# A change to a kernel

A Trainium2 kernel in raw Bass. Each change is traced through the code before it is run; then its result is given, and at the end why.

## The inputs

From the reference program:

~~~python
D_MODEL = 2048
BATCH = 1
SEQ = 256
DEPTH = 1
GLA_HEADS = 4
GLA_DK = (D_MODEL // 2) // GLA_HEADS
GLA_DV = D_MODEL // GLA_HEADS
GLA_GATE_RANK = 16
GLA_GATE_NORMALIZER = 16.0
GLA_CHUNK = 64
MLA_HEADS = 16
MLA_Q_RANK = D_MODEL // 4
MLA_KV_RANK = 512
MLA_NOPE = 128
MLA_ROPE = 64
MLA_V = 128
ROPE_THETA = 10000.0
Q_BLOCK = 128
FFN_HIDDEN = ((8 * D_MODEL // 3 + 255) // 256) * 256
NORM_EPS = 1e-6
N_MOD = 6
IN_WIDTHS = (GLA_HEADS * GLA_DK, GLA_HEADS * GLA_DK, GLA_HEADS * GLA_DV, GLA_HEADS * GLA_DV,
             GLA_GATE_RANK, MLA_Q_RANK, MLA_KV_RANK, MLA_ROPE, D_MODEL, D_MODEL)
IN_TOTAL = sum(IN_WIDTHS)
DEPTH_2 = 2
HEAD_DIM = 128
RET_HEADS = 6
RET_W = RET_HEADS * HEAD_DIM
RET_CHUNK = 128
DIFF_HEADS = 4
DIFF_QK = HEAD_DIM // 2
DIFF_W = DIFF_HEADS * HEAD_DIM
LRU_W = 768
LRU_BLOCKS = 8
LRU_BW = LRU_W // LRU_BLOCKS
CONV_W = 4
LRU_C = 8.0
D_MIX = RET_W + DIFF_W + LRU_W
D_IN = sum(SPLIT_SIZES)
EPS = 1e-6
_drawn_inputs = setup_inputs
def setup_inputs(seed=0):
    out = dict(first_inputs(seed))
    for name, value in second_inputs(seed + 1).items():
        if name != "x":
            out[name + "_2"] = value
    return out
def setup_inputs(seed=0):
    import zlib
    import numpy as np
    out = dict(_drawn_inputs(seed))
    spreads = {}
    factors = {'norm_mix_g': 5.543,
     'gla_onorm_g': 8.0,
     'mla_q_norm_g': 8.0,
     'mla_kv_norm_g': 8.0,
     'norm_ffn_g': 4.69,
     'lru_ba_2': 49.81,
     'lru_bx_2': 25.188}
    for name, (base, spread) in spreads.items():
        noise = np.random.default_rng([zlib.crc32(name.encode()), seed]).standard_normal(out[name].shape)
        drawn = base * np.exp(spread * noise) if base else spread * noise
        out[name] = __import__('jax').numpy.asarray(drawn.astype(out[name].dtype))
    for name, factor in factors.items():
        out[name] = (out[name] * factor).astype(out[name].dtype)
    return out
~~~

## The kernel

This version passes the check below. Parts that the changes do not touch are left out, as marked.

~~~python
import math
from contextlib import ExitStack
import numpy as np
import concourse.bass as bass
from concourse import mybir
F32 = mybir.dt.float32
F32R = mybir.dt.float32r
I32 = mybir.dt.int32
ACT = mybir.ActivationFunctionType
ALU = mybir.AluOpType
AX_X = mybir.AxisListType.X
P = 128
S = 256
D = 2048
KD = D // P
EPS = 1e-6
IN1 = 11344
FH = 5632
IN2 = 6656
NEG = -1e30
C_ID = 0
C_ONE = 128
C_MB = 256
C_RM = 640
C_INVF = 1024
C_GINV = 1152
C_GI = 1164
C_EPS = 1176
C_UNIT = 1177
C_HALF = 1178
NCST = 1180
NLVL = 9
NMASK = 8
INV_TWO_PI = 1.0 / (2.0 * math.pi)
MAGIC = 12582912.0
PI_F = 3.1415925
def two_pi_parts():
    parts, rest = [], 2.0 * math.pi
    for _ in range(3):
        e = math.floor(math.log2(rest)) - 8
        p = math.floor(rest / 2.0 ** e) * 2.0 ** e
        parts.append(p)
        rest -= p
    return parts + [rest]
# ... lines 45 to 83 left out
class Queue:
    def __init__(self, sem):
        self.sem, self.items, self.count, self.met = sem, [], 0, {}
    def unmet(self, after):
        need = {}
# ... lines 89 to 100 left out
    def __call__(self, f, *after, inc=True):
        self.items.append((self.unmet(after), f, (self.sem, 1) if inc else None))
        if inc:
            self.count += 1
            return (self.sem, self.count)
        return None
    def dma(self, f, sem, *after):
        self.items.append((self.unmet(after), f, (sem, 16)))
    def now(self):
        return (self.sem, self.count)
    def emit(self, eng):
        for waits, f, inc in self.items:
            for sem, v in waits:
                eng.wait_ge(sem, v)
            ins = f(eng)
            if inc:
                ins.then_inc(*inc)
class Counted:
    def __init__(self, sem):
        self.sem, self.count = sem, 0
    def add(self, q, f, *after):
        self.count += 16
        q.dma(f, self.sem, *after)
        return (self.sem, self.count)
    def token(self):
        return (self.sem, self.count)
class Banks:
    def __init__(self, aps):
        self.aps, self.free, self.held, self.n = aps, [[] for _ in aps], [False] * len(aps), 0
    def get(self):
        i = self.n % len(self.aps)
        assert not self.held[i]
        self.n += 1
        self.held[i] = True
        return i, self.aps[i], self.free[i]
    def put(self, i, *toks):
        self.held[i] = False
        self.free[i] = list(toks)
def kernel_body(nc, I, CST, LVL, MSK, out, dbg=None):
    with ExitStack() as ctx:
        program(nc, ctx, I, CST, LVL, MSK, out, dbg)
def program(nc, ctx, I, CST, LVL, MSK, out, dbg):
    def sem(name):
        return ctx.enter_context(nc.semaphore(name))
    pe, act, dve, pool, sp = (Queue(sem(f"q_{n}")) for n in ("pe", "act", "dve", "pool", "sp"))
    base = (nc.sbuf_base + 63) // 64 * 64
    limit = nc.sbuf_usable_end
    used = [0]
    def at(name, off, shape, dt=F32):
        size = 4
        for s in shape:
            size *= s
        assert off % 32 == 0 and base + off + size <= limit, (name, off, size, limit - base)
        return nc.alloc_sbuf_tensor_at(name, [P] + list(shape), dt, offset=base + off)
    def take(name, shape, dt=F32):
        n = 4
        for s in shape:
            n *= s
        off = used[0]
        used[0] = (off + n + 31) // 32 * 32
        return at(name, off, shape, dt)
    KB = 1024
    NRAW, NW = 5, 4
    RAW = take("raw", [NRAW, 2, 512])
    WHI = take("whi", [NW, 2, 512], F32R)
    WLO = take("wlo", [NW, 2, 512], F32R)
    RAW_FIRST = at("raw_first", NRAW * 4 * KB, [2 * NW, 2, 512])
    h_off = used[0]
    HH = take("hh", [KD, S], F32R)
    HL = take("hl", [KD, S], F32R)
    x_off = used[0]
    X = take("xs", [2, D])
# ... lines 173 to 178 left out
    COS = take("cosv", [2, 128])
    SIN = take("sinv", [2, 128])
    stat = take("stat", [832])
    wk2 = used[0]
    acc = take("acc", [2, 2, 512])
    brow = take("brow", [512])
    wk = used[0]
    def w1(name, kb, shape, dt=F32):
        return at(name, wk + int(kb * KB), shape, dt)
    def w2(name, kb, shape, dt=F32):
        return at(name, wk2 + int(kb * KB), shape, dt)
    if dbg is not None:
        print("work memory, KB:", (limit - base - wk) / KB, (limit - base - wk2) / KB)
    gp = [ctx.enter_context(nc.psum_tensor(f"gp{i}", [P, 512], F32)) for i in range(4)]
    tp = Banks([ctx.enter_context(nc.psum_tensor(f"tp{i}", [P, 512], F32)) for i in range(4)])
    gp_free = [[], []]
    nstat = [0]
    def scol(n):
        a = nstat[0]
        nstat[0] += n
        assert nstat[0] <= 832
        return stat[:, a:a + n]
    ident = cst[:, C_ID:C_ID + P]
    ones = cst[:, C_ONE:C_ONE + P]
    epsc = cst[:, C_EPS:C_EPS + 1]
    unit = cst[:, C_UNIT:C_UNIT + 1]
    def everything():
        return [q.now() for q in (pe, act, dve, pool)]
    def mm(o, l, r, start, stop, *after, inc=False, skip=False):
        return pe(lambda e: e.matmul(o, l, r, start=start, stop=stop, skip_group_check=skip), *after, inc=inc)
    def tr(o, i, n, *after, inc=False):
        return pe(lambda e: e.transpose(o, i, ident[0:n, 0:n]), *after, inc=inc)
    def a_fn(o, i, fn, *after, scale=1.0, bias=None, accum=None):
        kw = {"scale": scale}
        if bias is not None:
            kw["bias"] = bias
        if accum is not None:
            kw["accum_out"] = accum
        return act(lambda e: e.activation(o, i, fn, **kw), *after)
    def a_copy(o, i, *after, scale=None):
        if scale is None:
            return a_fn(o, i, ACT.Copy, *after)
        return a_fn(o, i, ACT.Identity, *after, scale=scale)
    def tt(o, a, b, op, *after):
        return dve(lambda e: e.tensor_tensor(o, a, b, op), *after)
    def ts(o, i, s1, s2, op0, op1, *after):
        if s2 is None:
            return dve(lambda e: e.tensor_scalar(o, i, s1, None, op0), *after)
        return dve(lambda e: e.tensor_scalar(o, i, s1, s2, op0, op1), *after)
    def stt(o, a, s, b, op0, op1, *after):
        return dve(lambda e: e.scalar_tensor_tensor(out=o, in0=a, scalar=s, in1=b, op0=op0, op1=op1), *after)
    def split(hi, lo, src, scale, *after):
        a = a_copy(hi, src, *after, scale=scale)
        if scale is None:
            d = tt(lo, src, hi.bitcast(F32), ALU.subtract, a, *after)
        else:
            d = stt(lo, src, scale, hi.bitcast(F32), ALU.mult, ALU.subtract, a, *after)
        return [a, d]
    def split_bank(parts, *after):
        a = [a_copy(hi, src, *after, scale=scale) for hi, lo, src, scale in parts]
        return a + [stt(lo, src, scale, hi.bitcast(F32), ALU.mult, ALU.subtract, a, *after) for hi, lo, src, scale in parts]
    def rsqrt(dst, ss, n, *after):
        d = ts(dst, ss, 1.0 / n, EPS, ALU.mult, ALU.add, *after)
        return pool(lambda e: e.tensor_tensor(dst, dst, cst[:, C_HALF:C_HALF + 2][:, 0:dst.shape[1]], ALU.pow), d, first)
    def dump(name, ap, *toks):
        if dbg is not None and name in dbg:
            dbg_c.add(sp, lambda e: e.dma_start(dbg[name], ap), *toks)
    c_first = Counted(sem("d_first"))
    c_x = Counted(sem("d_x"))
    c_lvl = Counted(sem("d_lvl"))
    c_gk = Counted(sem("d_gk"))
    c_wa = Counted(sem("d_wa"))
    c_row = Counted(sem("d_row"))
    c_xr = [Counted(sem(f"d_xr{i}")) for i in range(2)]
    c_out = Counted(sem("d_out"))
    c_gb = Counted(sem("d_gb"))
    dbg_c = Counted(sem("d_dbg"))
    x_rows = I["x"].rearrange("o (t p) d -> p (o t) d", p=P)
    rows1 = w1("rows1", 0, [P])
# ... lines 258 to 260 left out
    G_MIX, G_FFN, G_ON, G_QN, G_KVN, G_PRE, G_SUB, G_FIN = 0, 16, 32, 36, 40, 44, 76, 78
    NR1 = 94
    R_CW, R_CB, R_BA, R_BX, R_LAM = 0, 48, 60, 72, 84
    NR2 = 96
    def row_load(rows, r0, ap, n):
        src = ap.rearrange("(r p) -> r p", p=P)
        c_first.add(sp, lambda e: e.dma_start(rows[r0:r0 + n, :], src))
    crow = w1("crow", 20, [P])
    c_c = Counted(sem("d_c"))
    c_c.add(act, lambda e: e.dma_start(crow[0:16, :], I["c"][0].rearrange("(r p) -> r p", p=P)))
    c_c.add(act, lambda e: e.dma_start(cst[:, C_ID:C_ID + P], CST[:, C_ID:C_ID + P]))
    NFIRST = NRAW + 2 * NW
    raw_sem = [Counted(sem(f"d_raw{i}")) for i in range(NFIRST)]
    chunks = []
    st = {"dma": 0, "prep": 0, "w": 0}
# ... lines 276 to 278 left out
    def raw_slot(n):
        return n % NFIRST if chunks[n]["first"] else n % NRAW
    def raw_at(s, kn=2):
        buf = RAW[:, s, :, :] if s < NRAW else RAW_FIRST[:, s - NRAW, :, :]
        return buf if kn == 2 else buf.rearrange("p a b -> p (a b)").rearrange("p (k n) -> p k n", k=kn)
    def do_dma(n):
        c = chunks[n]
        s = raw_slot(n)
        c["raw"] = s
        for dst, src in c["src"]:
            o = raw_at(s, c["kn"])[:, :, dst]
            raw_sem[s].add(sp, lambda e, o=o, src=src: e.dma_start(o, src), raw_free[s])
        c["here"] = raw_sem[s].token()
        raw_last[s] = n
    def do_prep(n):
        c = chunks[n]
        if c["kind"] == "ada":
            (ada_first_unit if c["job"]["b"] < 8 else ada_unit)(c["job"], c["ci"])
            return
        w, s, N = st["w"] % NW, c["raw"], c["N"]
        st["w"] += 1
        c["w"] = w
        a = a_copy(WHI[:, w, :, 0:N], RAW[:, s, :, 0:N], c["here"], w_free[w])
        d = tt(WLO[:, w, :, 0:N], RAW[:, s, :, 0:N], WHI[:, w, :, 0:N].bitcast(F32), ALU.subtract, a, c["here"], w_free[w])
        c["ready"] = [a, d]
        raw_free[s] = [a, d]
    LOOK = 3
    def run_ahead(n):
        while st["prep"] < min(n + LOOK + 1, len(chunks)):
            while st["dma"] < len(chunks) and raw_last[raw_slot(st["dma"])] < st["prep"]:
                if st["dma"] == 4:
                    first_loads()
                do_dma(st["dma"])
                st["dma"] += 1
            do_prep(st["prep"])
            st["prep"] += 1
    side = []
    def launch(gen):
        side.append(gen)
        return gen
    def step():
        for g in list(side):
            if next(g, "end") == "end":
                side.remove(g)
    def drain(*gens):
        for g in gens:
            while g in side:
                step()
    jobs = []
    counters = {"g": 0}
    def gemm(name, wsrc, K, N, stat_of, evac, pre=None, order=None, turned=False, kn=2):
        order = order or tuple(range(0, K, kn))
        job = {"turned": turned, "kn": kn,"name": name, "N": N, "K": K, "stat": stat_of, "evac": evac, "pre": pre, "kind": "gemm", "chunks": [], "order": order}
        for k in order:
            job["chunks"].append({"kind": "w", "kn": kn, "first": False, "N": N * kn // 2, "src": wsrc(k)})
        jobs.append(job)
    def cols(ap, k, c0, n, kn=2):
        return ap[k * P:(k + kn) * P, c0:c0 + n].rearrange("(k p) n -> p k n", p=P)
    def wcols(ap, c0, n, k0=0, kn=2):
        return lambda k: [(slice(0, n), cols(ap, k0 + k, c0, n, kn))]
    def ada(b):
        w = I["ada_w"][0]
        job = {"kind": "ada", "b": b, "chunks": []}
        for k in range(0, KD, 2):
            job["chunks"].append({"kind": "ada", "kn": 2, "first": b < 8, "N": 512, "src": [(slice(0, 512), cols(w, k, b * 512, 512))]})
        return job
# ... lines 345 to 375 left out
    def gc(r, n=1):
        return gcol[:, r:r + n]
    def gr(r, n=1):
        return gcol[:, NR1 + r:NR1 + r + n]
# ... lines 380 to 403 left out
    def tables():
# ... lines 405 to 413 left out
        yield
        for part in two_pi_parts():
            d = stt(ang[:, :, :], nrnd[:, :, :], -part, ang[:, :, :], ALU.mult, ALU.add, d)
        d = ts(ang[:, :, :], ang[:, :, :], PI_F, -PI_F, ALU.min, ALU.max, d)
        a1 = a_fn(SIN[:, :, :], ang[:, :, :], ACT.Sin, d)
        a2 = a_fn(nrnd[:, :, :], ang[:, :, :], ACT.Sin, d, scale=0.5)
        for _ in range(3):
            yield
        d = stt(COS[:, :, :], nrnd[:, :, :], -2.0, nrnd[:, :, :], ALU.mult, ALU.mult, a2)
        d = ts(COS[:, :, :], COS[:, :, :], 1.0, None, ALU.add, None, d)
        tok["rope"] = [a1, d]
        yield
        for l in range(2):
            lam_init = 0.8 - 0.6 * math.exp(-0.3 * l)
            junk = w1(f"junk{l}", 57 + l, [2, 64])
            ds = []
            for n in range(2):
                ds.append(dve(lambda e, n=n, l=l, junk=junk: e.tensor_tensor_reduce(
                    out=junk[:, n, :], in0=lamv[:, l, 2 * n, :], in1=lamv[:, l, 2 * n + 1, :], scale=1.0, scalar=0.0,
                    op0=ALU.mult, op1=ALU.add, accum_out=lamc[:, l, n:n + 1]), first))
            a = a_fn(lamc[:, l, 2:4], lamc[:, l, 0:2], ACT.Exp, ds)
            yield
            yield
            d = tt(lamc[:, l, 4:5], lamc[:, l, 3:4], lamc[:, l, 2:3], ALU.subtract, a)
            yield
            d = ts(lamc[:, l, 5:6], lamc[:, l, 4:5], -lam_init, None, ALU.add, None, d)
            d = ts(lamc[:, l, 6:7], gc(G_SUB + l), 1.0 - lam_init, None, ALU.mult, None, d, gains)
            tok[f"lam{l}"] = [d]
            yield
        a = a_fn(clam[:, 0, :], gr(R_LAM, 12), ACT.Abs, gains)
        a = a_fn(clam[:, 0, :], clam[:, 0, :], ACT.Exp, a, scale=-1.0)
        a = a_fn(clam[:, 0, :], clam[:, 0, :], ACT.Ln, a, bias=unit)
        yield
        yield
        yield
        d = stt(clam[:, 1, :], gr(R_LAM, 12), 0.0, clam[:, 0, :], ALU.min, ALU.subtract, a)
        d1 = ts(clam[:, 2, :], clam[:, 1, :], -8.0, None, ALU.mult, None, d)
        d2 = ts(clam[:, 0, :], clam[:, 1, :], 8.0, None, ALU.mult, None, d)
        tok["clam"] = [d1, d2]
        tok["tables"] = everything()
    launch(start())
    acc_free = [[], []]
    row_free = [[]]
    GM = w1("gm", 16, [D])
    GF = w1("gf", 48, [D])
    def ada_block(job):
        b = job["b"]
        v, jb = b // 4, b % 4
        s = job["seq"] % 2
        yield
        i, bk, fr = tp.get()
        if v in (2, 5):
            mm(bk[:, :], ones, acc[:, s, 0, :], True, False, job["tok"], first, fr)
            mm(bk[:, :], ones, acc[:, s, 1, :], False, False)
            t = mm(bk[:, :], ones[0:1, :], brow[0:1, :], False, True, job["row"], inc=True)
            dst = GM if v == 2 else GF
            a = a_copy(dst[:, jb * 512:(jb + 1) * 512], bk[:, :], t, tok["mla_ok" if v == 2 else "ffn_ok"])
            tok.setdefault(f"gate{v}", []).append(a)
        else:
            for n in range(4):
                mm(bk[:, n:n + 1], acc[:, s, 0, n * P:(n + 1) * P], ones[:, 0:1], True, False, job["tok"], first, fr)
                mm(bk[:, n:n + 1], acc[:, s, 1, n * P:(n + 1) * P], ones[:, 0:1], False, False)
                t = mm(bk[:, n:n + 1], brow[0:1, n * P:(n + 1) * P], ones[0:1, 0:1], False, True, job["row"], inc=True)
            kt = slice(4 * jb, 4 * jb + 4)
            if v in (0, 3):
                a = a_copy(modc[:, 0 if v == 0 else 2, kt], bk[:, 0:4], t)
            else:
                g = gcol[:, (G_MIX if v == 1 else G_FFN) + 4 * jb:(G_MIX if v == 1 else G_FFN) + 4 * jb + 4]
                a = stt(modc[:, 1 if v == 1 else 3, kt], bk[:, 0:4], 1.0, g, ALU.add, ALU.mult, t, gains)
            tok.setdefault(f"mod{v}_{jb}", []).append(a)
        tp.put(i, a)
        acc_free[s] = [t]
        row_free[0] = [t]
        if v == 0:
            launch(first_norm(jb))
    ada_gens = []
    AROW = w1("arow", 36, [2, 512])
    def ada_first_block(job):
        b = job["b"]
        v, jb = b // 4, b % 4
        s = job["seq"] % 2
        row = gp[2 + s][0:1, :]
        mm(row, ones[:, 0:1], acc[:, s, 0, :], False, False, job["acc"], first)
        t = mm(row, ones[0:1, 0:1], brow[0:1, :], False, True, job["row"], inc=True)
        acc_free[s] = row_free[0] = [t]
        a = a_copy(AROW[0:1, s, :], row, t, arow_free[s])
        row_bank_free[s] = [a]
        gp_free[1] = row_bank_free
        yield
        yield
        i, cb, fr = tp.get()
        for n in range(4):
            t = tr(cb[:, n:n + 1], AROW[0:1, s, n * P:(n + 1) * P], 1, a, fr, inc=(n == 3))
        kt = slice(4 * jb, 4 * jb + 4)
        if v == 0:
            a = a_copy(modc[:, 0, kt], cb[:, 0:4], t)
        else:
            a = stt(modc[:, 1, kt], cb[:, 0:4], 1.0, gc(G_MIX + 4 * jb, 4), ALU.add, ALU.mult, t, gains)
        tok[f"mod{v}_{jb}"] = [a]
        tp.put(i, a)
        arow_free[s] = [t]
        if v == 0:
            launch(first_norm(jb))
    row_bank_free = [[], []]
    arow_free = [[], []]
    def ada_first_unit(job, ci):
        c = job["chunks"][ci]
        b = job["b"]
        if ci == 0:
            job["seq"] = len(ada_gens)
            drain(*ada_gens[-2:-1])
            row = I["ada_b"][:, b * 512:(b + 1) * 512]
            job["row"] = c_row.add(pool, lambda e: e.dma_start(brow[0:1, :], row), row_free[0])
        s, k = job["seq"] % 2, 2 * ci
        src, col = raw_at(c["raw"]), cact[:, 0, :]
        if ci == 0:
            d = ts(acc[:, s, 0, :], src[:, 0, :], col[:, k:k + 1], None, ALU.mult, None, c["here"], t_c, acc_free[s])
        else:
            d = stt(acc[:, s, 0, :], src[:, 0, :], col[:, k:k + 1], acc[:, s, 0, :], ALU.mult, ALU.add, c["here"], job["acc"])
        job["acc"] = [d]
        if ci % 4 == 3:
            t = stt(acc[:, s, 0, :], src[:, 1, :], col[:, k + 1:k + 2], acc[:, s, 0, :], ALU.mult, ALU.add, c["here"], d)
            job["acc"] = [t]
        else:
            t = mm(gp[2 + s][0:1, :], col[:, k + 1:k + 2], src[:, 1, :], ci == 0, False, c["here"], t_c, row_bank_free[s], inc=True)
        raw_free[c["raw"]] = [d, t]
        if c["raw"] >= NRAW:
            w_free[(c["raw"] - NRAW) % NW] += [d, t]
        if ci == len(job["chunks"]) - 1:
            g = ada_first_block(job)
            next(g)
            ada_gens.append(launch(g))
    def ada_unit(job, ci):
        c = job["chunks"][ci]
        b = job["b"]
        if ci == 0:
            job["seq"] = len(ada_gens)
            drain(*ada_gens[-1:])
        s = job["seq"] % 2
        if ci == 0:
            row = I["ada_b"][:, b * 512:(b + 1) * 512]
            job["row"] = c_row.add(pool, lambda e: e.dma_start(brow[0:1, :], row), row_free[0])
            job["tok"] = [None, None]
        for kk in range(2):
            k = 2 * ci + kk
            src = RAW[:, c["raw"], kk, :]
            if ci == 0:
                job["tok"][kk] = ts(acc[:, s, kk, :], src, cact[:, 0, k:k + 1], None, ALU.mult, None, c["here"], t_c, acc_free[s])
            else:
                job["tok"][kk] = stt(acc[:, s, kk, :], src, cact[:, 0, k:k + 1], acc[:, s, kk, :], ALU.mult, ALU.add, c["here"],
                                     job["tok"][kk])
        raw_free[c["raw"]] = list(job["tok"])
        if ci == len(job["chunks"]) - 1:
            ada_gens.append(launch(ada_block(job)))
    def gemm_unit(job, ci):
        c = job["chunks"][ci]
        N = job["N"]
        if ci == 0:
            if job["pre"]:
                job["pre"]()
            job["g"] = counters["g"] % 2
            counters["g"] += 1
        g = job["g"]
        K = job["K"]
        w = c["w"]
        for k in job["order"][ci:ci + 3]:
            for kk in range(job["kn"]):
                job["stat"](k + kk)
        if job["turned"]:
            kn = job["kn"]
            wh, wl = (b[:, w, :, :] if kn == 2 else b[:, w, :, :].rearrange("p a b -> p (a b)").rearrange("p (k n) -> p k n", k=kn)
                      for b in (WHI, WLO))
            banks = []
            for n, c0 in enumerate(range(0, N, P)):
                banks.append(gp[2 * g + n][0:min(P, N - c0), 0:S])
            for kk in range(kn):
                k = job["order"][ci] + kk
                hh, hl, need = job["stat"](k)
                for n, o in enumerate(banks):
                    fs = slice(n * P, n * P + o.shape[0])
                    mm(o, wh[:, kk, fs], hh, k == 0, False, need, c["ready"], gp_free[g])
                    mm(o, wl[:, kk, fs], hh, False, False)
                    last = mm(o, wh[:, kk, fs], hl, False, k == K - 1, inc=(kk == kn - 1 and n == len(banks) - 1))
        else:
            banks = [gp[2 * g][:, 0:N], gp[2 * g + 1][:, 0:N]]
            for kk in range(2):
                k = 2 * ci + kk
                hh, hl, need = job["stat"](job["order"][ci] + kk)
                for t, o in enumerate(banks):
                    tk = slice(t * P, (t + 1) * P)
                    mm(o, hh[:, tk], WHI[:, w, kk, 0:N], k == 0, False, need, c["ready"], gp_free[g])
                    mm(o, hh[:, tk], WLO[:, w, kk, 0:N], False, False)
                    last = mm(o, hl[:, tk], WHI[:, w, kk, 0:N], False, k == K - 1, inc=(kk == 1 and t == 1))
        w_free[w] = [last]
        if ci == len(job["chunks"]) - 1:
            gp_free[g] = job["evac"](banks, last)
    h_tok = [None] * KD
    hraw = w1("hraw", 60, [2, 2, S])
    hraw_free = [[], []]
    def first_norm(j):
        need = [xn, tok[f"mod0_{j}"], tok[f"mod1_{j}"]]
        yield from norm_T(X, modc[:, 1, :], modc[:, 0, :], need, hraw, hraw_free, [], range(4 * j, 4 * j + 4, 2))
        if j == 3:
            tok["h_done"] = everything()
            lvl_loads()
            launch(tables())
    def norm_T(src, a_col, b_col, need, hr, hr_free, free, ks):
        for k in ks:
            i, bk, fr = tp.get()
            for n in range(2):
                for t in range(2):
                    t_ = tr(bk[:, (2 * n + t) * P:(2 * n + t + 1) * P], src[:, t, (k + n) * P:(k + n + 1) * P], P,
                            need, fr, inc=(n == 1 and t == 1))
            tok["turned"] = t_
            if b_col is None:
                r = split_bank([(HH[:, k + n, :], HL[:, k + n, :], bk[:, n * S:(n + 1) * S], a_col[:, k + n:k + n + 1]) for n in range(2)],
                               t_, need, free)
                tp.put(i, r)
            else:
                s = (k // 2) % 2
                ds = [a_fn(hr[:, s, n, :], bk[:, n * S:(n + 1) * S], ACT.Identity, t_, need, hr_free[s], scale=a_col[:, k + n:k + n + 1],
                           bias=b_col[:, k + n:k + n + 1]) for n in range(2)]
                tp.put(i, ds)
                r = split(HH[:, k:k + 2, :], HL[:, k:k + 2, :], hr[:, s, :, :], None, ds, free)
                hr_free[s] = r
            h_tok[k] = h_tok[k + 1] = r
            yield
    def Hs(k):
        while h_tok[k] is None:
            step()
        return HH[:, k, :], HL[:, k, :], h_tok[k]
    w_in = I["w_in"][0]
    o_q, o_k, o_v, o_g = 0, 1024, 2048, 4096
    o_gk, o_cq, o_ckv, o_kr, o_ga, o_gb = 6144, 6160, 6672, 7184, 7248, 9296
    LOGA = w1("loga", 0, [2, 1024])
    QT = w1("qt", 8, [8, S])
    KT = w1("kt", 16, [8, S])
    FF = w1("ff", 24, [4, S])
    QF = w1("qf", 28, [4, S])
    KF = w1("kf", 32, [4, S])
    AT = w1("at", 36, [3, 4, P])
    LV = w1("lv", 42, [NLVL, P])
    MK = w1("mk", 46.5, [NMASK, P], I32)
    GKR = w1("gkr", 50.5, [2, 64])
    PGT = w1("pgt", 51, [S])
    KRF = w1("krf", 52, [S])
    SG = w1("sg", 53, [2, D])
    GKW = w1("gkw", 53, [1024])
    STG = [w1(f"stg{i}", 69 + 4 * i, [2, 512]) for i in range(2)]
    KRT = w1("krt", 80.5, [S])
    KRS = w1("krs", 78, [2, 2, 64])
    V = at("v", x_off, [2, D])
    OGH = w1("ogh", 0, [KD, S], F32R)
    OGL = w1("ogl", 16, [KD, S], F32R)
    stg_free = [[], []]
    nstg = [0]
    def stage(ps, t, scale=None, fn=ACT.Copy):
        s = nstg[0] % 2
        nstg[0] += 1
        N = ps[0].shape[1]
        r = [a_copy(STG[s][:, n, 0:N], ps[n], t, stg_free[s], scale=None if scale is None else scale[:, n:n + 1]) for n in range(2)]
        return s, r
    first_w = []
    def lvl_loads():
        need = tok["h_done"]
        c_lvl.add(pool, lambda e: e.dma_start(LV[:, :, :], LVL.rearrange("p (l t) -> p l t", l=NLVL)), need)
        c_lvl.add(pool, lambda e: e.dma_start(MK[:, :, :], MSK.rearrange("p (l t) -> p l t", l=NMASK)), need)
        c_gk.add(pool, lambda e: e.dma_start(GKW[64:80, :], I["gla_gk_w"][0]), need)
        c_gk.add(pool, lambda e: e.dma_start(GKW[80:81, :], I["gla_gk_b"]), need)
    def ev_gk(ps, t):
        d = dve(lambda e: e.memset(PGT[64:96, :], 1.0), tok["h_done"])
        r = [a_copy(PGT[64:80, :], ps[0][64:80, :], t, d), a_copy(KRF[0:64, :], ps[0][0:64, :], t, tok["h_done"])]
        gens["gk"] = launch(gk_gen(*r))
        return r
    gens = {}
    def gk_gen(pgt, krf):
        yield
        rr = []
        for t in range(2):
            for n in range(2):
                i, bk, fr = tp.get()
                t1 = mm(bk[:, :], PGT[64:81, t * P:(t + 1) * P], GKW[64:81, n * 512:(n + 1) * 512], True, True, pgt, c_gk.token(), fr, inc=True)
                la = LOGA[:, t, n * 512:(n + 1) * 512]
                a = a_fn(la, bk[:, :], ACT.Abs, t1, tok["h_done"])
                a = a_fn(la, la, ACT.Exp, a, scale=-1.0)
                a = a_fn(la, la, ACT.Ln, a, bias=unit)
                d = stt(la, bk[:, :], 0.0, la, ALU.min, ALU.subtract, a)
                tp.put(i, d)
                rr.append(d)
            yield
        tok["loga"] = rr
        tok["gkw_free"] = [t1]
        i, bk, fr = tp.get()
        for t in range(2):
            t1 = tr(bk[:, t * 64:(t + 1) * 64], KRF[0:64, t * P:(t + 1) * P], 64, krf, fr, inc=(t == 1))
        a = a_copy(GKR[:, :, :], bk[:, 0:P].rearrange("p (a b) -> p a b", a=2), t1, tok["h_done"])
        tp.put(i, a)
        while "rope" not in tok:
            yield
        c_, s_ = COS[:, :, 0:32], SIN[:, :, 0:32]
        k1, k2 = GKR[:, :, 0:32], GKR[:, :, 32:64]
        d1 = tt(KRS[:, :, 0, 0:32], k1, c_, ALU.mult, a, tok["rope"], tok["h_done"])
        d2 = tt(KRS[:, :, 0, 32:64], k2, c_, ALU.mult)
        d3 = tt(KRS[:, :, 1, 0:32], k2, s_, ALU.mult)
        d4 = tt(KRS[:, :, 1, 32:64], k1, s_, ALU.mult)
        d5 = tt(KRS[:, :, 0, 0:32], KRS[:, :, 0, 0:32], KRS[:, :, 1, 0:32], ALU.subtract, d1, d3)
# ... lines 720 to 728 left out
    def ev_T(dst, f0, key):
        def ev(ps, t):
            r = [a_copy(dst[:, f0 + n, :], ps[n], t, tok["h_done"]) for n in range(2)]
            tok.setdefault(key, []).extend(r)
            return r
        return ev
    def ev_v(j):
        def ev(ps, t):
            r = [a_copy(V[:, n, j * 512:(j + 1) * 512], ps[n], t, tok["h_done"]) for n in range(2)]
            tok.setdefault("v", []).extend(r)
            return r
        return ev
    def gkw_done():
        while "gkw_free" not in tok:
            step()
        return tok["gkw_free"]
    def ev_g(j):
        def ev(ps, t):
            r = [a_fn(SG[:, n, j * 512:(j + 1) * 512], ps[n], ACT.Silu, t, tok["tables"], gkw_done()) for n in range(2)]
            tok.setdefault("sg", []).extend(r)
            return r
        return ev
# ... lines 751 to 860 left out
    LATS = {n: (w1(f"l{n}h", 36 + 8 * j, [4, S], F32R), w1(f"l{n}l", 40 + 8 * j, [4, S], F32R)) for j, n in enumerate(("q", "k"))}
    def ev_lat(name, gain):
        def ev(ps, t):
# ... lines 864 to 871 left out
            def gen():
# ... lines 873 to 886 left out
                stg_free[s] = [t1]
            gens["lat" + name] = launch(gen())
            return r
        return ev
    M = at("m", x_off, [4, 2, 512])
    SGA = STG
    def ev_ga(j):
        def ev(ps, t):
            s = nstg[0] % 2
            nstg[0] += 1
            r = [a_fn(STG[s][:, n, :], ps[n], ACT.Sigmoid, t, stg_free[s]) for n in range(2)]
            tok["sga"] = (s, r)
            return r
        return ev
    def ev_ygla(j):
        def ev(ps, t):
            s, r = tok["sga"]
            ds = [tt(M[:, j, n, :], ps[n], STG[s][:, n, :], ALU.mult, t, r, tok["v_free"]) for n in range(2)]
            stg_free[s] = ds
            tok.setdefault("m", []).extend(ds)
            if j == 3:
                tok["ogfree"] = [t]
            return ds
        return ev
    def og_stat(k):
        return OGH[:, k, :], OGL[:, k, :], tok["og"][k // 2 * 2]
    def lat_stat(name):
        def f(k):
            return LATS[name][0][:, k, :], LATS[name][1][:, k, :], tok["lat" + name][k // 2 * 2]
        return f
    OTA = (w1("otah", 0, [8, S], F32R), w1("otal", 8, [8, S], F32R))
    OTB = (at("otbh", h_off, [8, S], F32R), at("otbl", h_off + 8 * KB, [8, S], F32R))
    QSS = [w1("qs0", 24, [2, 2, 192]), w1("qs1", 81.5, [2, 2, 192])]
    RR = w1("rr", 27, [2, 2, 64])
    RB = w1("rb", 28, [2, 2, 64])
    QNT = w1("qnt", 29, [2, S])
    QRT = w1("qrt", 31, [S])
    KNT = w1("knt", 32, [2, S])
    SX = [w1("sx0", 34, [384]), w1("sx1", 68, [384])]
    SGB = w1("sgb", 52, [4, 2, 512])
    KV = [w1(f"kv{i}", 69.5 + 4 * i, [2, 2, 256]) for i in range(2)]
    PT = [w1(f"pt{i}", 77.5 + 1.5 * i, [384]) for i in range(2)]
    qs_free, kv_free, pair_free, sx_free, pt_free = [[], []], [[], []], [[]], [[], []], [[], []]
    def ev_q(p):
        def ev(ps, t):
            r = [a_copy(QSS[p % 2][:, n, :, :], ps[n].rearrange("p (a b) -> p a b", a=2), t, qs_free[p % 2], tok["mla_ok"]) for n in range(2)]
            tok["qs"] = r
            return r
        return ev
    def ev_kv(p):
        def ev(ps, t):
            s = p % 2
            r = [a_copy(KV[s][:, n, :, :], ps[n].rearrange("p (a b) -> p a b", a=2), t, kv_free[s], tok["mla_ok"]) for n in range(2)]
            gens[f"pair{p}"] = launch(pair_gen(p, tok["qs"], r))
            return r
        return ev
    MSCALE = float(192) ** -0.5
    def softmax_rows(bk, t1, sx, sxf, scale):
        d = tt(sx[:, :], bk[:, 0:384], cst[:, C_MB:C_MB + 384], ALU.add, t1, sxf)
        mx, nm, sm, rc = scol(2), scol(2), scol(2), scol(2)
        cut = [slice(0, P), slice(P, 384)]
        m = [dve(lambda e, n=n: e.tensor_reduce(mx[:, n:n + 1], sx[:, cut[n]], AX_X, ALU.max), d) for n in range(2)]
        d1 = ts(nm, mx, -scale, None, ALU.mult, None, m)
        a = [a_fn(sx[:, cut[n]], sx[:, cut[n]], ACT.Exp, d, d1, bias=nm[:, n:n + 1], scale=scale, accum=sm[:, n:n + 1]) for n in range(2)]
        r = dve(lambda e: e.reciprocal(rc, sm), a)
        return d, a, r, rc, cut
# ... lines 953 to 1032 left out
    def ot_stat(k):
        o = OTA if k < 8 else OTB
        while k // 2 not in tok.get("ot", {}):
            step()
        return o[0][:, k % 8, :], o[1][:, k % 8, :], tok["ot"][k // 2]
    def ev_gb(j):
        def ev(ps, t):
            r = [a_fn(SGB[:, j, n, :], ps[n], ACT.Sigmoid, t, tok["sg_free"]) for n in range(2)]
            tok.setdefault("sgb", []).append(r)
            if j == 3:
                tok["h_free"] = [t]
            return r
        return ev
    MT = [(w1("mtah", 24, [8, S], F32R), w1("mtal", 36, [8, S], F32R)), (w1("mtbh", 68, [8, S], F32R), w1("mtbl", 44, [8, S], F32R))]
    def ev_ymla(j):
        def ev(ps, t):
# ... lines 1049 to 1054 left out
            def gen():
                yield
                for h in range(2):
# ... lines 1058 to 1069 left out
                    yield
            gens[f"mt{j}"] = launch(gen())
            return ds
        return ev
    def mt_stat(k):
        o = MT[k // 8]
        while k // 2 * 2 not in tok.get("mt", {}):
            step()
        return o[0][:, k % 8, :], o[1][:, k % 8, :], tok["mt"][k // 2 * 2]
    XR = [w1(f"xr{i}", 56 + 4 * i, [2, 512]) for i in range(2)]
    XJ = w1("xj", 76, [512])
# ... lines 1081 to 1084 left out
    def ev_xo(j):
        def ev(ps, t):
            s = j % 2
            lt = c_xr[s].add(pool, lambda e: e.dma_start(XR[s][:, :, :], x_cols[:, :, j, :]), xr_free[s], tok["sgb_free"])
            ds = []
            for n in range(2):
# ... lines 1091 to 1097 left out
            if j == 3:
                h_tok[:] = [None] * KD
                launch(ffn_norm())
            return ds
        return ev
    def row_norm(xss_, need):
        ss, rs = scol(2), scol(2)
        ds = [dve(lambda e, n=n: e.reduce_sum(ss[:, n:n + 1], xss_[:, 4 * n:4 * n + 4], AX_X), need) for n in range(2)]
        return rs, rsqrt(rs, ss, D, ds)
    XN = w1("xn", 0, [2, D])
    GFB = w1("gfb", 76, [D])
    XQ = w1("xq", 68, [2, 512])
    AH = w1("ah", 0, [24, S], F32R)
    AL = w1("al", 24, [24, S], F32R)
    SL = [w1(f"sl{i}", 56 + 4 * i, [2, S]) for i in range(2)]
    hraw2 = w1("hraw2", 64, [2, 2, S])
    def ffn_norm():
# ... lines 1115 to 1119 left out
        def scale(j):
            cj = slice(j * 512, (j + 1) * 512)
            need.append([ts(XN[:, t, cj], X[:, t, cj], rs[:, t:t + 1], None, ALU.mult, None, a, tok["x2"], free) for t in range(2)])
# ... lines 1123 to 1130 left out
        tok["xn_free"] = [tok["turned"]]
        tok["gfb"] = c_gb.add(pool, lambda e: e.dma_start(GFB[:, :], I["final_norm_g"].partition_broadcast(P)), tok["ffn_ok"])
    f_cnt = [0]
    def ev_fg(ps, t):
        s = f_cnt[0] % 2
        f_cnt[0] += 1
        r = [a_fn(SL[s][:, n, :], ps[n], ACT.Silu, t, sl_free[s], tok["ffn_ok"]) for n in range(2)]
        tok["sl"] = (s, r)
        return r
    sl_free = [[], []]
    a_tok = {}
    def ev_fu(k0):
        def ev(ps, t):
            s, r = tok["sl"]
            ds = [tt(SL[s][:, n, :], SL[s][:, n, :], ps[n], ALU.mult, t, r) for n in range(2)]
            a_tok[k0] = sl_free[s] = split(AH[:, k0:k0 + 2, :], AL[:, k0:k0 + 2, :], SL[s][:, :, :], None, ds, tok["a_free"], tok["xn_free"])
            return ds
        return ev
    def a_stat(k):
        while k // 2 * 2 not in a_tok:
            step()
        return AH[:, k, :], AL[:, k, :], a_tok[k // 2 * 2]
    def later_T(gen):
        yield
        yield from gen
    x3j = w1("x3j", 64, [512])
    def ev_dn(half, j):
        def ev(ps, t):
# ... lines 1159 to 1172 left out
            if half == 1:
                if j == 0:
                    h_tok[:] = [None] * KD
                launch(later_T(norm_T(X, cact[:, 1, :], None, [tok["x3"][-2:], d_fp], None, None, tok["h_read"], range(4 * j, 4 * j + 4, 2))))
                if j == 3:
                    launch(layer_first())
            return ds
        return ev
    YD = w1("yd", 72, [2, 512])
# ... lines 1182 to 1190 left out
    def pre_v():
        gens["gla"] = launch(gla_gen())
    for j in range(4):
        gemm("v", wcols(w_in, o_v + 512 * j, 512), KD, 512, Hs, ev_v(j), pre=pre_v if j == 0 else None)
# ... lines 1195 to 1198 left out
    def pre_ygla():
        drain(gens["gla"])
# ... lines 1201 to 1204 left out
    def pre_q0():
        drain(gens["latq"], gens["latk"])
        tok["mla_ok"] = everything()
# ... lines 1208 to 1217 left out
    def pre_wout():
        tok["sgb_free"] = everything()
# ... lines 1220 to 1229 left out
    MXH = w2("mxh", 0, [KD, S], F32R)
    MXL = w2("mxl", 16, [KD, S], F32R)
    LXT = w2("lxt", 32, [6, 260])
    XC = w2("xc", 38.25, [6, S])
    LA = w2("la", 44.25, [3, S])
    LI = w2("li", 47.25, [3, S])
    DQT = w2("dqt", 32, [4, S])
    DKT = w2("dkt", 44.25, [4, S])
    DV = w2("dv", 48.25, [2, 512])
    DG = w2("dg", 52.25, [2, 512])
    WA = w2("wa", 56.25, [2, 14, P])
    RQT = w2("rqt", 56.25, [6, S])
    RKT = w2("rkt", 62.25, [6, S])
    RAT = [w2("rat0", 68.25, [384]), w2("rat1", 90.25, [384])]
    DSX = [w2(f"dsx{i}", 91.75 + 1.5 * i, [384]) for i in range(2)]
    DPT = w2("dpt", 94.75, [384])
    RV = w2("rv", 70.25, [2, 768])
    RG = w2("rg", 76.25, [2, 768])
    ST2 = [w2(f"st2{i}", 82.25 + 4 * i, [2, 512]) for i in range(2)]
    Y = w2("y", 32, [2, D])
    GP = w2("gpost", 56.25, [D])
    YJ = w2("yj", 70.25, [512])
# ... lines 1252 to 1262 left out
    def post_norm_start(l):
        free = everything()
        z = pool(lambda e: e.memset(WA[:, :, :, :], 0.0), free)
        for w, name in enumerate(("lru_wa_2", "lru_wx_2")):
            for n, r0, r1, c0, c1, pr, pc, pair in pieces:
                slot = pairs.index(pair)
                src = I[name][l, n:n + 5:4, r0:r1, c0:c1].rearrange("b r c -> r b c")
                dst = WA[pr:pr + r1 - r0, w, slot:slot + 8:7, pc:pc + c1 - c0]
                c_wa.add(pool, lambda e, dst=dst, src=src: e.dma_start(dst, src), z)
        tok["wa"] = [c_wa.token(), z]
    def layer_first():
        while any(x is None for x in h_tok):
# ... lines 1275 to 1306 left out
    def stage2(ps, t, fn=None):
        s = nst2[0] % 2
        nst2[0] += 1
        drain(st2_owner[s])
        N = ps[0].shape[1]
        r = [a_fn(ST2[s][:, n, 0:N], ps[n], fn or ACT.Identity, t, st2_free[s], tok["rs_tok"], scale=tok["rs"][:, n:n + 1]) for n in range(2)]
        return s, r
    def after(*names):
        for n in names:
            while n not in lay or lay[n] in side:
                yield
    def ev_lx(l, half):
        def ev(ps, t):
            layer_ready(l)
            s, r = stage2(ps, t)
            def gen():
# ... lines 1323 to 1342 left out
                if half == 1:
                    lay["lru"] = launch(lru_gen(l))
            st2_owner[s] = lay[f"lx{half}"] = launch(gen())
            return r
        return ev
    def lru_gen(l):
        for hb in range(2):
# ... lines 1350 to 1353 left out
            sg = []
            for w, (dst, row) in enumerate(((r_, R_BA), (LI[:, :, :], R_BX))):
                for m in range(3):
                    i, bk, fr = tp.get()
# ... lines 1358 to 1361 left out
                    a = a_fn(dst[:, m, :], bk[:, 0:S], ACT.Sigmoid, t1, xc, tok["l_ok"], lay.get("li_free"),
                             bias=gr(row + 6 * l + m0 + m))
                    tp.put(i, a)
                    sg.append(a)
# ... lines 1366 to 1388 left out
    def ev_lg(l, half):
        def ev(ps, t):
            layer_ready(l)
            s, r = stage2(ps, t, ACT.Silu)
            def gen():
                yield
                yield from after("lru")
                for m in range(3):
                    mt = 3 * half + m
                    i, bk, fr = tp.get()
                    for q in range(2):
                        t1 = tr(bk[:, q * P:(q + 1) * P], ST2[s][:, q, m * P:(m + 1) * P], P, r, fr, inc=(q == 1))
                    d = tt(XC[:, mt, :], XC[:, mt, :], bk[:, 0:S], ALU.mult, t1, tok["lruh"][half])
                    tp.put(i, d)
                    tok["mx"][10 + mt] = split(MXH[:, 10 + mt, :], MXL[:, 10 + mt, :], XC[:, mt, :], None, d, tok["l_ok"])
                st2_free[s] = [t1]
            st2_owner[s] = lay[f"lg{half}"] = launch(gen())
            return r
        return ev
# ... lines 1408 to 1421 left out
    RSCR = w2("rscr", 90.25, [2, 0 + 1]) if False else None
    def ev_rope(l, dst, f0, nt, nh, hd, tab, key, name, wait_for):
        def ev(ps, t):
            layer_ready(l)
            s, r = stage2(ps, t)
            def gen():
# ... lines 1428 to 1446 left out
                st2_free[s] = [t1]
            st2_owner[s] = lay[name] = launch(gen())
            return r
        return ev
    def layer_ready(l):
        while tok.get("layer") != l:
            step()
    def ev_keep(l, dst, c0, key, fn, wait_for=()):
        def ev(ps, t):
            layer_ready(l)
            for w in wait_for:
                while w not in lay or lay[w] in side:
                    step()
            need = [tok[w + "_done"] for w in wait_for]
            N = ps[0].shape[1]
            r = [a_fn(dst[:, n, c0:c0 + N], ps[n], fn, t, tok["l_ok"], need, tok["rs_tok"], scale=tok["rs"][:, n:n + 1]) for n in range(2)]
            tok[key].extend(r)
            return r
        return ev
    def ret_gen(l, which):
# ... lines 1467 to 1508 left out
        if lay.get("retdone0") and lay.get("retdone1"):
            tok["gp"] = c_gb.add(pool, lambda e: e.dma_start(GP[:, :], I["post_norm_g_2"][l].partition_broadcast(P)), everything())
    def diff_gen(l):
        yield from after("dq", "dk")
# ... lines 1513 to 1566 left out
    def mx_stat(k):
        while k not in tok["mx"]:
            step()
        return MXH[:, k, :], MXL[:, k, :], tok["mx"][k]
    def ev_y(l, j):
        def ev(ps, t):
# ... lines 1573 to 1582 left out
            if j == 3:
                h_tok[:] = [None] * KD
                launch(layer_end(l))
            return r
        return ev
# ... lines 1588 to 1591 left out
        def add(j):
            cj = slice(j * 512, (j + 1) * 512)
            xt.append([stt(X[:, n, cj], Y[:, n, cj], rs[:, n:n + 1], X[:, n, cj], ALU.mult, ALU.add, a, lay["y"], tok["x"]) for n in range(2)])
# ... lines 1595 to 1616 left out
    for l in range(2):
        W = I["w_in_2"][l]
        def start_ret(l=l):
            for which in range(2):
                lay[f"ret{which}"] = launch(ret_gen(l, which))
        def start_diff(l=l):
            lay["diff"] = launch(diff_gen(l))
        def proj(name, j, n, ev, pre=None):
            gemm(name, wcols(W, OFF2[name] + n * j, n), KD, n, Hs, ev, pre=pre)
# ... lines 1626 to 1641 left out
        def pre_out():
            tok["h_read"] = [pe.now()]
# ... lines 1644 to 1648 left out
    for job in jobs:
# ... lines 1650 to 1656 left out
    for n, (job, ci) in enumerate(units):
# ... lines 1658 to 1666 left out
    for job, ci in merged:
        job["chunks"][ci].update(job=job, ci=ci)
        chunks.append(job["chunks"][ci])
    for n, (job, ci) in enumerate(merged):
# ... lines 1671 to 1679 left out
    def _(e):
        for waits, f, inc in sp.items:
            for s_, v in waits:
                e.wait_ge(s_, v)
            if f:
                f(e).then_inc(*inc)
    @block.tensor
    def _(e):
        pe.emit(e)
    @block.scalar
    def _(e):
        act.emit(e)
    @block.vector
    def _(e):
        dve.emit(e)
    @block.gpsimd
    def _(e):
        pool.emit(e)
_INS = ["x", "c", "positions", "ada_w", "ada_b", "norm_mix_g", "w_in", "gla_gk_w", "gla_gk_b", "gla_onorm_g", "gla_wo",
        "mla_q_norm_g", "mla_wuq", "mla_kv_norm_g", "mla_wukv", "mla_wo", "w_out", "norm_ffn_g", "ffn_w_in", "ffn_w_down",
# ... lines 1700 to 1702 left out
def kernel(**inputs):
# ... lines 1704 to 1709 left out
    for name in _INS:
        a = _np.ascontiguousarray(inputs[name])
        arrays[f"in_{name}_dram"] = a
        args[name] = nc.dram_tensor(f"in_{name}_dram", a.shape, _mybir.dt.from_np(a.dtype), kind="ExternalInput").ap()
    tables = []
    for name, a in zip(("cst", "lvl", "msk"), constants()):
        arrays[f"const_{name}_dram"] = a
        tables.append(nc.dram_tensor(f"const_{name}_dram", a.shape, _mybir.dt.from_np(a.dtype), kind="ExternalInput").ap())
    out = nc.dram_tensor("out_0_dram", (1, S, D), F32, kind="ExternalOutput").ap()
# ... lines 1719 to 1722 left out
~~~

## The check

Each version is built for the chip and then run in the instruction-level simulator with its race detector on. The run must end, and the outputs must be finite and agree with the reference within bounds. A version can fail by a data race, a semaphore race, a deadlock, NaN or inf, wrong values, a read of memory that it has not written, or a refusal by the build. The simulator fills memory that was never written with NaN and refuses most reads of bytes that still belong to an earlier tile. The race detector takes semaphore waits and drains, with what follows from them, as order. Queue order serves between TensorE's matmuls and transposes, except in the row-tile case below; on another engine it does not order a compute instruction's write after an earlier compute instruction's read, whatever the distance. It also counts as data races, when nothing orders them, two engines on one PSUM bank and 32-partition quadrant, reads included; two matmuls from different row tiles of one tiling mode into one bank and quadrant; and two Pool instructions in which different Q7 cores both read or both write the same 16 partitions, the cores being counted from each operand's start partition. A wait on an engine's compute instruction covers its earlier compute instructions. Most reads of SBUF or PSUM bytes last written under another tensor's name are refused, padding included.

## Change 1, to the kernel above

~~~diff
--- before.py
+++ after.py
@@ -493,9 +493,11 @@
         v, jb = b // 4, b % 4
         s = job["seq"] % 2
         row = gp[2 + s][0:1, :]
+        yield
+        yield
         mm(row, ones[:, 0:1], acc[:, s, 0, :], False, False, job["acc"], first)
-        t = mm(row, ones[0:1, 0:1], brow[0:1, :], False, True, job["row"], inc=True)
-        acc_free[s] = row_free[0] = [t]
+        t = mm(row, ones[0:1, 0:1], brows[s][0:1, :], False, True, job["row"], inc=True)
+        acc_free[s] = brow_free[s] = row_free[0] = [t]
         a = a_copy(AROW[0:1, s, :], row, t, arow_free[s])
         row_bank_free[s] = [a]
         gp_free[1] = row_bank_free
@@ -515,6 +517,7 @@
         if v == 0:
             launch(first_norm(jb))
     row_bank_free = [[], []]
+    brows, brow_free, c_rows = [brow, w1("brow2", 40, [512])], [[], []], [Counted(sem(f"d_row{i}")) for i in range(2)]
     arow_free = [[], []]
     def ada_first_unit(job, ci):
         c = job["chunks"][ci]
@@ -523,7 +526,8 @@
             job["seq"] = len(ada_gens)
             drain(*ada_gens[-2:-1])
             row = I["ada_b"][:, b * 512:(b + 1) * 512]
-            job["row"] = c_row.add(pool, lambda e: e.dma_start(brow[0:1, :], row), row_free[0])
+            o = brows[job["seq"] % 2]
+            job["row"] = c_rows[job["seq"] % 2].add(pool, lambda e: e.dma_start(o[0:1, :], row), brow_free[job["seq"] % 2])
         s, k = job["seq"] % 2, 2 * ci
         src, col = raw_at(c["raw"]), cact[:, 0, :]
         if ci == 0:
@@ -540,9 +544,7 @@
         if c["raw"] >= NRAW:
             w_free[(c["raw"] - NRAW) % NW] += [d, t]
         if ci == len(job["chunks"]) - 1:
-            g = ada_first_block(job)
-            next(g)
-            ada_gens.append(launch(g))
+            ada_gens.append(launch(ada_first_block(job)))
     def ada_unit(job, ci):
         c = job["chunks"][ci]
         b = job["b"]
@@ -611,6 +613,7 @@
     hraw = w1("hraw", 60, [2, 2, S])
     hraw_free = [[], []]
     def first_norm(j):
+        yield
         need = [xn, tok[f"mod0_{j}"], tok[f"mod1_{j}"]]
         yield from norm_T(X, modc[:, 1, :], modc[:, 0, :], need, hraw, hraw_free, [], range(4 * j, 4 * j + 4, 2))
         if j == 3:
@@ -634,6 +637,7 @@
                 ds = [a_fn(hr[:, s, n, :], bk[:, n * S:(n + 1) * S], ACT.Identity, t_, need, hr_free[s], scale=a_col[:, k + n:k + n + 1],
                            bias=b_col[:, k + n:k + n + 1]) for n in range(2)]
                 tp.put(i, ds)
+                yield
                 r = split(HH[:, k:k + 2, :], HL[:, k:k + 2, :], hr[:, s, :, :], None, ds, free)
                 hr_free[s] = r
             h_tok[k] = h_tok[k + 1] = r
~~~

### Trace

1. The hunks.
- Hunk 1, `ada_first_block`: two `yield`s go before the two closing matmuls into `gp[2 + s][0:1, :]`. The bias operand becomes `brows[s]`, and the new `brow_free[s]` receives `[t]`.
- Hunk 2: new `brows` (`brow`, and `brow2` at `wk` + 40 KB, 512 fp32), `brow_free`, semaphores `d_row0` and `d_row1`.
- Hunk 3, `ada_first_unit`: the bias DMA goes to `brows[seq % 2]`, counts on `c_rows[seq % 2]` and waits on `brow_free[seq % 2]`.
- Hunk 4: `next(g)` is removed, so the block's first part is queued by `step()`.
- Hunk 5, `first_norm`: one `yield` before `need`.
- Hunk 6, `norm_T`: one `yield` between `tp.put(i, ds)` and `split`.

2. `brow2` placement. It takes 40 to 42 KB. `AROW` is 36 KB + 2·512·4 B = 36 to 40 KB and `LV` starts at 42 KB, so neither overlaps. `AT` covers 36 to 42 KB and `LATS` 36 to 52 KB, so both alias it. The old `brow` lay below `wk` and had no such neighbours. The last reader of `brow2` is the TensorE bias matmul of seq 7. The writers of `AT` and `LATS` are in left-out lines. `first_norm(3)` sets `tok["h_done"] = everything()` after all eight blocks are queued, so any writer gated on it follows that read. Temporaries of `start` and `tables` are also left out. As an operand, `brows[s][0:1, :]` is fp32 in SBUF on partition 0, written by the DMA under the same name before the read, through `job["row"]`.

3. Bias DMA and semaphores, taking the first blocks as seq 0 to 7. At ci = 0 of seq n, `drain(*ada_gens[-2:-1])` finishes block n−2. `brow_free[n % 2]` therefore holds that block's `t` before the DMA is queued.
- Seq 0 and 1: no wait, tokens `d_row0` ≥ 16 and `d_row1` ≥ 16.
- Seq 2: waits for `t` of block 0, token `d_row0` ≥ 32.
- Seq 7: waits for `t` of block 5, token `d_row1` ≥ 64.
Could two DMAs be in flight on one semaphore? DMA n waits for the matmul that itself waited for DMA n−2 in full. One transfer per semaphore remains.

4. Reuse of `acc`, `gp[2 + s]` and `AROW`. The same drain sets `acc_free[s]`, `row_bank_free[s]` and `arow_free[s]` from block n−2 before seq n uses slot s. The ci = 0 `ts` waits on `acc_free[s]`. The matmuls into the row wait on `row_bank_free[s]`, the ScalarE copy out of that bank. Block n−1, now deferred, works on the other slot: `gp[3]` while seq 2 writes `gp[2]`. Its two matmuls have start False. The Trainium skill, "PSUM — Partial Sum Buffer", states that a first matmul clears the written-bits only in the bank holding its output. Seq 2's start on `gp[2]` leaves the open group in `gp[3]` intact.

5. Late `acc` read. `mm(row, ones[:, 0:1], acc[:, s, 0, :], ..., job["acc"], first)` reads the job's own token, last set at ci = 7 (7 % 4 == 3) to the final `stt`. The delay does not alter it.

6. `gp_free[1] = row_bank_free` now runs two steps later. It is the same list object, already assigned by block 0. A gemm with g = 1 reads it when its matmuls are queued. Could that precede block 7's copy? `gemm_unit` first calls `job["stat"]`, and `Hs` steps until `h_tok[k]` is set. The first gemm has g = 0 and needs all 16 `h_tok`. `h_tok[12..15]` come from `first_norm(3)`, which needs `mod1_3` and `mod0_3`, so both last blocks have ended before any g = 1 gemm.

7. `first_norm` looks up `tok["mod1_j"]` at build time. It is launched by the v = 0 block, so the passing order must finish the v = 1 block of the same j first; the job order itself is left out. Is that order kept? Each block now takes 5 `next` calls: two yields, part one plus a yield, a yield, part two. Block n−1 is launched earlier than block n and both advance once per `step()`, so it ends first or earlier in the same pass. The added `yield` only delays the lookup. No missing key follows.

8. Hand-over to `ada_unit` (b ≥ 8). At ci = 0, `drain(*ada_gens[-1:])` finishes block 7, and block 6 with it or before. `row_free[0]` is then `t` of block 7. Seq 8 writes `brow`, last read by block 6's bias matmul. Does `t` of block 7 cover that? Block 6's matmul is queued earlier on TensorE, and a wait on an engine's compute instruction covers its earlier compute instructions. The earlier DMA into `brow` (seq 6) is ordered too, since that matmul waited on it. `c_row` now starts at 16 for seq 8, and `job["row"]` carries that value.

9. Hunk 6, banks. `tp.put(i, ds)` precedes the new `yield`, so no bank stays held and the assertion in `get` holds. The bank's readers are the two `ds` activations, and the next user waits on them.

10. Hunk 6, `hraw` slots. `hr_free[s] = r` is now set one step after the write of `hr[:, s]`. Within one generator, k = 4j uses slot 0 and 4j+2 uses slot 1, in sequence. Can another generator write the slot between the write and the split? Steps after launch of `first_norm(j)`: 1 is the yield, 2 writes slot 0, 3 splits it, 4 writes slot 1, 5 splits it. A clash needs two generators that are level. `first_norm(j+1)` is launched when block n+2 ends. Block n+2 starts only after block n is drained, and then needs 5 `next` calls after its eight chunks. The gap is at least 5 steps. At exactly 5, slot 1's split has been queued, and the new generator writes slot 0 two steps later, waiting on `hraw_free[0]`.

11. Step 10 assumes the v = 0 blocks alternate with v = 1 blocks. If they are consecutive (seq 4 to 7), the gap between ends must be checked. The drain at seq n+1's start finishes only block n−1, so blocks n and n+1 are launched eight chunks apart. The steps between depend on the main loop, which is left out. With at least one step per chunk, the gap is 8. With steps from drains alone, each drain advances blocks whose launches are separated by the previous drain, and the spacing depends on those counts. The printed lines show no level pair.

12. `ffn_norm` also takes the `b_col` branch, with `hraw2`. Its calls are partly left out. A single generator keeps write, split and free in order. The `b_col is None` branch is unchanged.

13. Deadlock. Every token names an instruction already queued in build order, and the deferred matmuls wait only on earlier VectorE and DMA tokens. No cycle forms.

14. Weighing. No printed line shows a fault. The riskiest new access is seq 8's DMA into `brow`, closed by `row_free[0] = [t]` after the drain. Next come `brow2` under `AT`, closed where writers wait on `h_done`, and the `hraw` interleave, which would show as a race or wrong values. The forecast is a pass.

Verdict before the run: it passes the check (chance of passing: 77 in 100).

### Result

The version passed the check.

## Why change 1 passed

A near version failed with a data race:

~~~text
RaceCondition: Single-core race (core 0)
WRITE(brow_66) without proper synchronization with prior op READ(brow_66) which is PE instruction #13, but this WRITE is only synchronized with PE instructions through #9. The current op is SDMA packets on SWDGE queue 0 (qPoolDynamic) engines 0,1,2,3,4,5,6,7,8,9,10,11,12,13,14,15 (#1 on engine 0).
Prior Instruction I-3332 :  PE Matmult wait:S[d_row]>=16 out=[dt.float32@gp2_set:[[512, 1], [1, 512]]] in=[dt.float32@brow_66_set:[[512, 1], [1, 512]], dt.float32@cst_56_set+128:[[1180, 1], [1, 1]]] start_tensor_calc=False stop_tensor_calc=True tile_size=(32, 32) tile_position=(0, 0)  update:S[q_pe]++1
[cut]
~~~

From that version to this one:

~~~diff
--- before.py
+++ after.py
@@ -527,5 +527,6 @@
             drain(*ada_gens[-2:-1])
             row = I["ada_b"][:, b * 512:(b + 1) * 512]
-            job["row"] = c_row.add(pool, lambda e: e.dma_start(brow[0:1, :], row), row_free[0])
+            o = brows[job["seq"] % 2]
+            job["row"] = c_rows[job["seq"] % 2].add(pool, lambda e: e.dma_start(o[0:1, :], row), brow_free[job["seq"] % 2])
         s, k = job["seq"] % 2, 2 * ci
         src, col = raw_at(c["raw"]), cact[:, 0, :]
~~~

Removing `next(g)` and adding two `yield`s defers the bias matmul of `ada_first_block`. At ci = 0 of seq n, `drain(*ada_gens[-2:-1])` finishes only block n−2, so block n−1's read of its bias row need not be queued when seq n's DMA takes its tokens. The change survives this through the two lines `o = brows[job["seq"] % 2]` and the DMA on `c_rows[...]` that waits on `brow_free[job["seq"] % 2]`. The buffer written was last read by block n−2, and the drain has already set its token.

The near version kept `dma_start(brow[0:1, :], row)` with `row_free[0]`. The message reports a DMA write of `brow_66` ordered with TensorE only through #9, while the read is #13, the closing matmul into `gp2` with `wait:S[d_row]>=16`. That is block 0's bias matmul. The write is seq 1's DMA, queued while `row_free[0]` still lacked block 0's `t`: that matmul waits for seq 0's DMA, and from seq 2 on the drain has put block 0's `t` or a later one into `row_free[0]`.

The rule comes from the check and the message: a write after another engine's read needs a semaphore wait covering that read. In the original kernel, `next(g)` queued that matmul and set `row_free[0] = [t]` before the next job's DMA. In the passing version seq 8 still uses `row_free[0]`, after `drain(*ada_gens[-1:])`. The chip was not run.

The trace in hindsight. Step 3 decided it: the drain of block n−2 sets `brow_free[n % 2]` before the DMA, and the tokens 16, 16, 32 and 64 recount correctly. Step 8 closed the hand-over to `ada_unit`. Two statements are false, and neither touches the verdict. Step 2 says that the old `brow` had no aliasing neighbours, but `MXH` starts at `wk2` and its 16 KB cover `acc` (8 KB) and `brow` (2 KB). Step 6 says that `gp_free[1] = row_bank_free` runs two steps later; it ran at once under `next(g)` and now runs on the third `step()`, three steps later. Steps 2, 7, 11 and 12 rested on left-out lines: the writers of `AT` and `LATS`, the job order, the main loop's step count and the `ffn_norm` calls. Step 6 assumed that gemms alone read `gp_free[1]`. The simulator pass settles the `brow2` aliasing and the `hraw` interleave for the check. Step 14 ranked seq 8's DMA riskiest; the near run points at the first blocks' DMAs.

To carry over. When a change defers the queuing of a reader through a generator `yield`, check at each refill of that buffer which "free" token has been set at build time. The refill must target a buffer whose last reader is already queued, and where that reader is a compute instruction of another engine, with no draining barrier between the two, it must wait on a token that covers that reader: its own, or for example that of a later compute instruction of the same engine.
